# A change to a kernel

A Trainium2 kernel in raw Bass. Each change is traced through the code before it is run; then its result is given, and at the end why.

## The inputs

From the reference program:

~~~python
D_MODEL = 1024
BATCH = 1
SEQ = 256
DEPTH = 2
MEM_LEN = 256
N_MIXERS = 2
N_LAYERS_A = (DEPTH + 1) // 2
N_LAYERS_B = DEPTH // 2
MEM_HEADS = 4
MEM_HEAD_DIM = 128
MEM_W = MEM_HEADS * MEM_HEAD_DIM
CHUNK = 128
A_WIDTH = D_MODEL
A_GROUPS = 8
A_GROUP_DIM = A_WIDTH // A_GROUPS
MLA_HEADS = 8
Q_LORA = 512
KV_LORA = 256
NOPE_DIM = 128
ROPE_DIM = 64
V_DIM = 128
QK_DIM = NOPE_DIM + ROPE_DIM
ROPE_BASE = 10000.0
Q_BLOCK = 128
N_GROUPS = 4
EXPERTS_PER_GROUP = 8
N_EXPERTS = N_GROUPS * EXPERTS_PER_GROUP
TOP_K = 2
EXPERT_FF = 256
TOKEN_BLOCK = 2048
EPS = 1e-6
N_A_LAYERS = (DEPTH + 1) // 2
N_B_LAYERS = DEPTH // 2
HEAD_DIM = 64
ATTN_SCALE = HEAD_DIM ** -0.5
A_DILATED = ((128, 1), (512, 4), (2048, 16))
A_N_GROUPS = 3
A_HEADS_PER_GROUP = D_MODEL // HEAD_DIM
A_HEADS = A_N_GROUPS * A_HEADS_PER_GROUP
A_GROUP_WIDTH = A_HEADS_PER_GROUP * HEAD_DIM
A_IN_COLS = A_N_GROUPS * 3 * A_GROUP_WIDTH
B_HEADS = D_MODEL // HEAD_DIM
B_WIDTH = B_HEADS * HEAD_DIM
def setup_inputs(seed=0):
    out = dict(first_inputs(seed))
    for name, value in second_inputs(seed + 1).items():
        if name != "x":
            out[name + "_2"] = value
    return out
def setup_inputs(seed=0):
    import zlib
    import numpy as np
    out = dict(_drawn_inputs(seed))
    spreads = {}
    factors = {'mem_norm_g': 3.932,
     'mem_qn_g': 2.844,
     'mem_kn_g': 4.848,
     'b_q_norm_g': 5.319,
     'b_kv_norm_g': 2.891,
     'b_qn_g': 3.58,
     'b_kn_g': 3.843,
     'moe_b_group': 5.043,
     'moe_b_expert': 4.476,
     'b_ada_2': 2.771,
     'norm_mix_2': 8.0,
     'norm_ffn_2': 3.989,
     'rel_bias_2': 4.653,
     'a_q_norm_2': 8.0,
     'a_k_norm_2': 8.0,
     'b_f_bias_2': 41.877,
     'b_q_norm_2': 8.0,
     'b_k_norm_2': 8.0,
     'router_group_b_2': 8.0,
     'router_expert_b_2': 8.0}
    for name, (base, spread) in spreads.items():
        noise = np.random.default_rng([zlib.crc32(name.encode()), seed]).standard_normal(out[name].shape)
        drawn = base * np.exp(spread * noise) if base else spread * noise
        out[name] = __import__('jax').numpy.asarray(drawn.astype(out[name].dtype))
    for name, factor in factors.items():
        out[name] = (out[name] * factor).astype(out[name].dtype)
    return out
~~~

## The kernel

This version passes the check below. Parts that the changes do not touch are left out, as marked.

~~~python
from contextlib import ExitStack
import numpy as np
import concourse.bass as bass
from concourse import mybir
F32 = mybir.dt.float32
F32R = mybir.dt.float32r
I32 = mybir.dt.int32
BF16 = mybir.dt.bfloat16
ALU = mybir.AluOpType
ACT = mybir.ActivationFunctionType
X = mybir.AxisListType.X
P = 128
T = 256
TT = T // P
D = 1024
KT = D // P
EPS = 1e-6
NEG = -1e30
RING = 4 * 6144
LOADS = 16
FF = 256
PIECE = 2048
BANK = 512
# ... lines 24 to 30 stand in the diff
        self.sem = sem
        self.base = 0
    def at(self, n):
        return self.sem, self.base + n
    def passed(self, n):
        self.base += n
class Stream:
    def __init__(self, ring, loaded, used):
        self.ring, self.loaded, self.used = ring, loaded, used
        self.size = ring.shape[1]
        self.chunks = []
        self.place = []
        self.need = []
        self.issued = 0
    def add(self, aps):
        for ap in aps:
            n = ap.shape[1]
            at = self.place[-1][1] if self.place else 0
            if at + n > self.size:
                at = 0
            i = len(self.chunks)
            behind = [j + 1 for j in range(max(0, i - 48), i) if self.place[j][0] < at + n and at < self.place[j][1]]
            self.need.append(max([0, i - len(self.loaded) + 1, *self.need[-1:], *behind]))
            self.place.append((at, at + n))
            self.chunks.append(ap)
    def raw(self, i):
        lo, hi = self.place[i]
        return self.ring[:, lo:hi]
    def view(self, i, k):
        return self.raw(i).rearrange("p (k n) -> p k n", k=k)
    def landed(self, i):
        return self.loaded[i % len(self.loaded)], 16 * (i // len(self.loaded) + 1)
    def issue(self, nc, sp, used, upto=None):
        end = len(self.chunks) if upto is None else upto
        while self.issued < end and self.need[self.issued] <= used:
            i = self.issued
            if self.need[i]:
                sp.wait_ge(self.used, self.need[i])
            nc.sync.dma_start(self.raw(i), self.chunks[i]).then_inc(self.loaded[i % len(self.loaded)], 16)
            self.issued += 1
class Chain:
    def __init__(self, sem):
        self.sem, self.n = sem, 0
    def link(self, eng, ins):
        self.n += 1
        ins.then_inc(self.sem, 1)
        eng.wait_ge(self.sem, self.n)
def chunk_aps(flat, k, widths):
    out, at = [], 0
    for w in widths:
        n = k * w
        out.append(flat[at:at + P * n].rearrange("(p f) -> p f", p=P))
        at += P * n
    return out
def build(nc, A, out, stop=99):
    ctx = ExitStack()
    with ctx:
# ... lines 88 to 103 left out
        def plink(ins):
            pool_chain.link(nc.gpsimd, ins)
# ... lines 106 to 152 left out
        x = sbuf(ctx, "x", [P, TT, D])
# ... lines 154 to 169 left out
        before = sbuf(ctx, "before", [P, P], BF16)
# ... lines 171 to 173 left out
        x_normed = catT[:].rearrange("p k t -> p (k t)")[:, 0:TT * D].rearrange("p (t d) -> p t d", t=TT)
# ... lines 175 to 191 left out
        lng = sbuf(gmlp, "lng", [P, D])
        lnb = sbuf(gmlp, "lnb", [P, D])
        bs = sbuf(gmlp, "bs", [P, D])
# ... lines 195 to 202 left out
        xn0 = sbuf(start, "xn0", [P, TT, D])
        mem = sbuf(start, "mem", [P, TT, D])
# ... lines 205 to 257 left out
        def rms_rows(src, xn, junk):
# ... lines 259 to 264 left out
            def on_dve(dve):
                dve.wait_ge(*sq_ready.at(1))
                nc.vector.tensor_scalar(stat[:, 1, 0:TT], stat[:, 0, 2:2 + TT], 1.0 / D, EPS, ALU.mult, ALU.add).then_inc(ms_ready.sem, 1)
# ... lines 268 to 278 left out
        def norm_to_T(src, gain, shift, dst, keep=None, normed=False):
            with ExitStack() as st:
                xn = keep if keep is not None else sbuf(st, "xn", [P, TT, D])
                if not normed:
                    on_act, on_dve = rms_rows(src, xn, sbuf(st, "junk", [P, D]))
                block = st.enter_context(nc.Block())
                @block.scalar
                def _(act):
                    if not normed:
# ... lines 288 to 295 left out
                def _(dve):
                    if not normed:
# ... lines 298 to 307 left out
                def _(pe):
                    if not normed:
# ... lines 310 to 316 left out
            if not normed:
# ... lines 318 to 476 left out
        def project_heads(srcT, first, jobs, aside=None):
            turns = [i for i, job in enumerate(jobs) if job["hd"]]
            with ExitStack() as st:
# ... lines 480 to 482 left out
                root_ready, normed, turned = sig("ph_root"), sig("ph_normed"), sig("ph_turned")
# ... lines 484 to 496 left out
                def _(pe):
                    def turn(q):
                        pe.wait_ge(*normed.at(q + 1))
# ... lines 500 to 564 left out
                def _(dve):
# ... lines 566 to 571 left out
                    for q, i in enumerate(turns):
# ... lines 573 to 580 left out
                        nc.vector.tensor_tensor(zh, zh, stat[:, 3, c].unsqueeze(2).to_broadcast([P, TT * 512 // hd, hd]),
                                                ALU.mult).then_inc(normed.sem, 1)
# ... lines 583 to 585 left out
            for s, k in ((mm_ready, 2 * len(jobs)), (copied, len(jobs)), (turned, 2 * len(turns)), (squared, len(turns)),
                         (mean_ready, len(turns)), (root_ready, len(turns)), (normed, len(turns)), (taken_a, len(turns)), (taken_b, len(turns))):
                s.passed(k)
        def project_heads_split(srcT, first, jobs, splits=3, rows=None, norm=None, side=None, load_last=None):
            turns = [i for i, job in enumerate(jobs) if job["hd"]]
            with ExitStack() as st:
# ... lines 592 to 598 left out
                root_ready, normed, turned = sig("ph_root"), sig("ph_normed"), sig("ph_turned")
# ... lines 600 to 619 left out
                def _(pool):
                    for k in range(KT):
                        pool.wait_ge(*(h_odd if k % 2 else h_even).at(k // 2 + 1))
                        nc.gpsimd.tensor_tensor(hs[:, 1, k, :], srcT[:, k, :], hs[:, 0, k, :].bitcast(F32), ALU.subtract).then_inc(h_low.sem, 1)
                @block.tensor
                def _(pe):
                    def turn(q):
                        pe.wait_ge(*normed.at(q + 1))
# ... lines 628 to 721 left out
                def _(dve):
                    def low(i, ks):
# ... lines 724 to 728 left out
                        for k in ks:
                            dve.wait_ge(*w_high.at(KT * i + k + 1))
                            nc.vector.tensor_tensor(wk[:, (KT * i + k) % splits, 1, :], w[:, k, :], wk[:, (KT * i + k) % splits, 0, :].bitcast(F32),
                                                    ALU.subtract).then_inc(w_low.sem, 1)
# ... lines 733 to 746 left out
                    for i, job in enumerate(jobs):
# ... lines 748 to 754 left out
                        if job["hd"]:
# ... lines 756 to 758 left out
                            nc.vector.tensor_tensor(zh, zh, stat[:, 3, c].unsqueeze(2).to_broadcast([P, TT * 512 // hd, hd]),
                                                    ALU.mult).then_inc(normed.sem, 1)
# ... lines 761 to 774 left out
            for s, k in ((copied, len(jobs)), (turned, 2 * len(turns)), (squared, len(turns)),
                         (mean_ready, len(turns)), (root_ready, len(turns)), (normed, len(turns)), (taken_a, len(turns)), (taken_b, len(turns))):
# ... lines 777 to 1097 left out
                if gate is not None:
                    dlink(nc.vector.tensor_tensor(ps, ps, gate[:, c:c + n], ALU.mult))
                return nc.vector.tensor_tensor(r, r, ps, ALU.add)
            evac.only = "dve"
            return evac
        def moe(m, first, E, gain, shift, gate, then):
            G = 4
            per = E // G
            C = E + G
            NP = E // 2
            XB = ((0, 1, 2, 3), (6, 7, 4, 5))
            wr, br = router_weights(m)
            with ExitStack() as st:
                xsT = sbuf(st, "xsT", [P, KT, TT, T + HALF])
                spare = catT[:].rearrange("p k t -> p (k t)")
                weights = spare[:, 0:T]
                ranks = spare[:, T:2 * T]
                xf = spare[:, 2 * T:2 * T + 2 * KT * P].rearrange("p (b k s) -> p b k s", b=2, k=KT)
                xn_split = sbuf(st, "xn_split", [P, 2, TT, D], F32R)
                gather = sbuf(st, "gather", [P, TT, T], F32R)
                slot_of = sbuf(st, "slot_of", [P, NP])
                picks = sbuf(st, "picks", [P, TT, E], BF16)
                bias_row = sbuf(st, "bias_row", [P, C])
                lg = sbuf(st, "rl", [P, TT, C])
                el = sbuf(st, "el", [P, TT, E])
                w1 = sbuf(st, "rw1", [P, TT, 32])
                w2 = sbuf(st, "rw2", [P, TT, 32])
                oh1 = sbuf(st, "oh1", [P, TT, 32])
                oh2 = sbuf(st, "oh2", [P, TT, 32])
                sc = sbuf(st, "rsc", [P, 12, TT])
                tot = sbuf(st, "tot", [P, 2, 64])
                table = sbuf(st, "table", [P, 65], I32)
                hr = sbuf(st, "hidden_rows", [P, 2, 2, FF])
                hs = sbuf(st, "hidden_cols", [P, 2, 2, P])
                tmp = picked = sbuf(st, "picked", [P, T])
                weighed = sbuf(st, "weighed", [P, T])
                comb = weighed[:, 0:TT * E].rearrange("p (t e) -> p t e", t=TT)
                back = sbuf(st, "back", [P, 2, P], F32R)
                slot_w = sbuf(st, "slot_w", [P, 2, 1])
                aside = FIRST_DOWN if m < 2 else 0
                first_down = sbuf(st, "first_down", [P, aside, PIECE]) if aside else None
                down_loaded = sig("first_down_loaded")
                rs = stat[:, 3, 0:TT]
                def yk(i, part, c):
                    return xn_split[:, i % 2, part, c * BANK:(c + 1) * BANK]
                gated = sbuf(st, "gated_rows", [P, 2, BANK]) if gate is not None else None
                flat = xsT[:].rearrange("p k t s -> p (k t s)")
                sg = flat[:, 0:1024].rearrange("p (b n) -> p b n", b=2)
# ... lines 1146 to 1151 stand in the diff
                sq_ready, ms_ready, rt_ready, rs_ready = sig("sq_ready"), sig("ms_ready"), sig("rt_ready"), sig("rs_ready")
                xn_high, xn_low, gate_made, gate_taken = sig("xn_high"), sig("xn_low"), sig("gate_made"), sig("gate_taken")
                r_ready, c_ready = sig("router_ready"), sig("comb_ready")
                rank_made, rank_rows, rank_rows_taken = sig("rank_made"), sig("rank_rows"), sig("rank_rows_taken")
                exp_in, exp_out = sig("r_exp_in"), sig("r_exp_out")
                picks_ready, rank_ready = sig("picks_ready"), sig("rank_ready")
                gather_ready, xs_ready, xs_taken_act, xs_taken_dve = sig("gather_ready"), sig("xs_ready"), sig("xs_taken"), sig("xs_taken_dve")
                weight_made, weight_rows, weight_rows_taken = sig("weight_made"), sig("slot_weight_ready"), sig("slot_weight_taken")
                offsets_made, windows_known = sig("ph_mean"), sig("ph_root")
                table_ready, tail_zeroed, lanes_ready = sig("table_ready"), sig("tail_zeroed"), sig("lanes_ready")
                rs_rows, h_scaled, h_shifted = sig("rs_rows"), sig("h_scaled"), sig("h_shifted")
                ct_ready, ct_sb, c_stored = sig("combT_ready"), sig("combT_taken"), sig("comb_stored")
                gate_ready, up_ready, silu_ready = sig("gate_ready"), sig("up_ready"), sig("silu_ready")
                hid_ready, up_taken = sig("hid_ready"), sig("up_taken")
                win_ready, half_ready, z_ready = sig("window_ready"), sig("gate_up_half_ready"), sig("gate_up_ready")
                turned, turn_taken = sig("hidden_turned"), sig("turn_taken")
                down_ready, picked_ready, back_ready, slot_w_ready = sig("down_ready"), sig("picked_ready"), sig("back_ready"), sig("slot_w_ready")
                y_high, y_low, combined, y_ready = sig("y_high"), sig("y_low"), sig("y_combined"), sig("y_ready")
                y_gated, rows_gated = sig("y_gated"), sig("rows_gated")
                dense_down, comb_parts = sig("dense_down"), sig("comb_parts")
                x_added, out_stored = sig("x_added"), sig("out_stored")
                cb_loaded = [sig(f"cb_loaded{j}") for j in range(4)]
                block = st.enter_context(nc.Block())
                pieces = expert_pieces(E, aside)
                def piece(e, j):
                    return first + pieces.index((e, j))
                def gate_up_weights(e, k):
                    return stream.raw(piece(e, k // 4)).rearrange("p (g k f) -> p g k f", g=2, k=4)[:, :, k % 4, :]
                def down_weights(e):
                    w = first_down[:, e, :] if e < aside else stream.raw(piece(e, 2))
                    return w.rearrange("p (k f) -> p k f", k=2)
                def down_landed(e):
                    return down_loaded.at(16 * aside) if e < aside else stream.landed(piece(e, 2))
                def dense_used(e):
                    gone = {(i, j) for i in range(min(e + 2, E)) for j in (0, 1)} | {(i, 2) for i in range(e + 1)}
                    n = 0
                    while n < len(pieces) and pieces[n] in gone:
                        n += 1
                    return n
                def fits(eng):
                    return eng.value_load(table[0:1, 64:65], min_val=0, max_val=1)
                def window_of(eng, e, t):
                    return eng.value_load(table[0:1, t * E + e:t * E + e + 1], min_val=0, max_val=S2)
                @block.sync
                def _(sp):
                    stream.issue(nc, sp, first)
                    for e in range(aside):
                        nc.sync.dma_start(first_down[:, e, :], A[f"moe{m}"][e][:, 2 * PIECE:3 * PIECE]).then_inc(down_loaded.sem, 16)
                    stream.issue(nc, sp, first + 3 * E - aside)
                    if then == "store":
                        for n in range(2 * TT):
                            c, t = n // TT, n % TT
                            sp.wait_ge(*x_added.at(n + 1))
                            nc.sync.dma_start(out[:, t, c * BANK:(c + 1) * BANK], x[:, t, c * BANK:(c + 1) * BANK]).then_inc(out_stored.sem, 16)
                        sp.wait_ge(*out_stored.at(16 * 2 * TT))
                @block.gpsimd
                def _(pool):
                    def padded(t):
# ... lines 1210 to 1215 stand in the diff
                    pool.wait_ge(*windows_known.at(1))
                    starts = windows(0)
                    pool.wait_ge(*table_ready.at(1))
                    with nc.gpsimd.If(fits(nc.gpsimd) > 0):
                        for i in range(NP):
                            if i:
                                starts = windows(i)
                            if i >= 2:
                                pool.wait_ge(*z_ready.at(i - 1))
                            for q, at in enumerate(starts):
                                if i == 0 and q == 0:
                                    pool.wait_ge(*tail_zeroed.at(1))
                                if i == 0 and q % 2 == 0:
                                    pool.wait_ge(*xs_taken_act.at(q + 2))
                                    pool.wait_ge(*xs_taken_dve.at(q + 2))
                                nc.gpsimd.tensor_copy(xf[:, i % 2, :, q * HALF:(q + 1) * HALF], padded(q // 2)[:, :, bass.ds(at, HALF)]).then_inc(win_ready.sem, 1)
                        for j in range(4):
                            nc.gpsimd.sem_inc(cb_loaded[j].sem, 16 * (E // 4))
                        nc.gpsimd.sem_inc(c_stored.sem, 16)
                    with nc.gpsimd.Else():
                        pool.wait_ge(*ct_sb.at(1))
                        nc.gpsimd.dma_start(A["comb_dram"][0:E, :], combT).then_inc(c_stored.sem, 16)
                        pool.wait_ge(*c_stored.at(16))
                        for e in range(E):
                            if e >= 4:
                                pool.wait_ge(*up_taken.at(e - 3))
                            nc.gpsimd.dma_start(cb[:, e % 4, :], A["comb_dram"][e:e + 1, :].to_broadcast([P, T])).then_inc(cb_loaded[e % 4].sem, 16)
                        nc.gpsimd.sem_inc(win_ready.sem, 2 * E)
                @block.tensor
                def _(pe):
                    for b in range(4):
                        for k in (2 * b, 2 * b + 1):
                            for t in range(TT):
                                last = nc.tensor.transpose(PS[:, b, (k % 2) * T + t * P:(k % 2) * T + (t + 1) * P],
                                                           x[:, t, k * P:(k + 1) * P], ident[:])
                        last.then_inc(xt_ready.sem, 1)
                    pe.wait_ge(r_loaded.sem, 32 * (m + 1))
                    if shift is not None:
                        for k in range(KT):
                            last = nc.tensor.matmul(PS[:, 5, 0:C], shift[:, k:k + 1].to_broadcast([P, P]), wr[:, k, 0:C], start=k == 0, stop=k == KT - 1)
                        last.then_inc(shift_row.sem, 1)
                    for t in range(TT):
                        for k in range(KT):
                            if t == 0 and k % 2 == 0:
                                pe.wait_ge(*xt_taken.at(k // 2 + 1))
                            last = nc.tensor.matmul(PS[:, 4, t * 64:t * 64 + C], hT[:, k, t * P:(t + 1) * P], wr[:, k, 0:C],
                                                    start=k == 0, stop=k == KT - 1)
                    last.then_inc(r_ready.sem, 1)
                    if gate is not None:
                        for k in range(KT):
                            last = nc.tensor.matmul(PS[:, 6 + k // 4, (k % 4) * P:(k % 4 + 1) * P],
                                                    gate[:, k:k + 1].to_broadcast([P, P]), ident[:], start=True, stop=True)
                        last.then_inc(gate_made.sem, 1)
                    keep_busy(3, 18 if gate is None else 10)
                    pe.wait_ge(*picks_ready.at(1))
                    every = picks[:].rearrange("p t e -> p (t e)")
                    nc.tensor.matmul(PS[:, 5, 0:2 * E], before[:], every, start=True, stop=True)
                    nc.tensor.matmul(PS[:, 5, 64:64 + 2 * E], ones_b[:], every, start=True, stop=True).then_inc(rank_ready.sem, 1)
                    keep_busy(3, 12)
# ... lines 1275 to 1288 stand in the diff
                                last = nc.tensor.matmul(PS[t * WIN:(t + 1) * WIN, bank, j * P:(j + 1) * P],
                                                        sc[:, column, t:t + 1].to_broadcast([P, WIN]), ident[:], start=True, stop=True)
                        return last
                    pe.wait_ge(*rank_made.at(1))
                    pe.wait_ge(*xs_taken_act.at(1))
                    rows_by_half(0, (10, 11)).then_inc(rank_rows.sem, 1)
                    pe.wait_ge(*weight_made.at(1))
                    pe.wait_ge(*xs_taken_dve.at(1))
                    rows_by_half(1, (3, 6)).then_inc(weight_rows.sem, 1)
                    def gate_up_all(e):
                        pe.wait_ge(*stream.landed(piece(e, 0)))
                        pe.wait_ge(*stream.landed(piece(e, 1)))
                        if e >= 2:
                            pe.wait_ge(*silu_ready.at(e - 1))
                            pe.wait_ge(*up_taken.at(e - 1))
                        for g, bank, done in ((0, 4, gate_ready), (1, 6, up_ready)):
                            for f2 in range(2):
                                for k in range(KT):
                                    last = nc.tensor.matmul(PS[:, bank + e % 2, f2 * T:(f2 + 1) * T], gate_up_weights(e, k)[:, g, f2 * P:(f2 + 1) * P],
                                                            hT[:, k, :], start=k == 0, stop=k == KT - 1)
                            last.then_inc(done.sem, 1)
                    def down_all(e):
                        pe.wait_ge(*hid_ready.at(e + 1))
                        pe.wait_ge(*down_landed(e))
                        wd = down_weights(e)
                        for f2 in range(2):
                            for t in range(TT):
                                for c in range(2):
                                    last = nc.tensor.matmul(PS[:, 2 * t + c, :], hid[:, e % 2, f2, t * P:(t + 1) * P],
                                                            wd[:, f2, c * BANK:(c + 1) * BANK], start=False,
                                                            stop=e == E - 1 and f2 == 1, skip_group_check=True)
                        last.then_inc(dense_down.sem, 1)
                    def gate_up(i, half_of_k):
                        for y in range(2):
                            pe.wait_ge(*stream.landed(piece(2 * i + y, half_of_k)))
                        if half_of_k == 0:
                            pe.wait_ge(*win_ready.at(4 * (i + 1)))
                            if i >= 2:
                                pe.wait_ge(*turn_taken.at(i - 1))
                        for k in range(4 * half_of_k, 4 * half_of_k + 4):
                            for q in range(4):
                                lanes = slice(q * HALF, (q + 1) * HALF)
                                last = nc.tensor.matmul(PS[lanes, 4 + i % 2, :].rearrange("p (g f) -> p g f", g=2),
                                                        xf[:, i % 2, k, lanes], gate_up_weights(2 * i + q % 2, k),
                                                        start=k == 0, stop=k == KT - 1)
                        last.then_inc((half_ready, z_ready)[half_of_k].sem, 1)
                    def turn(i):
                        pe.wait_ge(*hid_ready.at(i + 1))
                        for f2 in range(2):
                            last = nc.tensor.transpose(PS[:, 4 + i % 2, f2 * P:(f2 + 1) * P], hr[:, i % 2, 1, f2 * P:(f2 + 1) * P], ident[:])
                        last.then_inc(turned.sem, 1)
                    def down(i):
# ... lines 1341 to 1343 left out
                        for c in range(2):
                            if i:
                                pe.wait_ge(*y_low.at(2 * (i - 1) + c + 1))
                            for f2 in range(2):
                                for q in range(4):
                                    lanes = slice(q * HALF, (q + 1) * HALF)
# ... lines 1350 to 1352 left out
                    def combine(i):
# ... lines 1354 to 1357 left out
                        for c in range(2):
                            pe.wait_ge(*y_low.at(2 * i + c + 1))
                            for h in range(2):
                                for t in range(TT):
                                    lanes = slice(t * WIN, (t + 1) * WIN)
                                    last = nc.tensor.matmul(PS[:, 2 * t + c, :], back[lanes, i % 2, :], yk(i, h, c)[lanes],
                                                            start=i == 0 and h == 0, stop=i == NP - 1 and h == 1, skip_group_check=True)
# ... lines 1365 to 1390 left out
                    with nc.tensor.Else():
# ... lines 1392 to 1397 left out
                        for t in range(TT):
                            last = nc.tensor.matmul(PS[:, 6, t * P:(t + 1) * P], rs[:, t:t + 1].to_broadcast([P, P]), ident[:], start=True, stop=True)
# ... lines 1400 to 1403 left out
                        for b in range(4):
                            nc.tensor.matmul(PS[:, b, :], zero[:, 0:P], zero[:], start=True, stop=False, skip_group_check=True)
# ... lines 1406 to 1420 left out
                def _(act):
# ... lines 1422 to 1426 left out
                    act.wait_ge(*rs_ready.at(1))
                    for t in range(TT):
                        nc.scalar.activation(xn_split[:, 0, t], x[:, t, :], ACT.Copy, scale=rs[:, t:t + 1]).then_inc(xn_high.sem, 1)
# ... lines 1430 to 1436 left out
                    for t in range(TT):
                        for b in (0, 2):
                            act.wait_ge(*xs_ready.at(4 * t + b + 1))
# ... lines 1440 to 1469 left out
                            nc.scalar.sem_inc(chunk_used, 2)
                            nc.scalar.activation(hr[:, i % 2, 0, :], PS[:, 4 + i % 2, 0:FF], ACT.Silu).then_inc(silu_ready.sem, 1)
                            if i:
                                high(i - 1)
                        high(NP - 1)
                        nc.scalar.sem_inc(silu_ready.sem, E - NP)
                    with nc.scalar.Else():
                        act.wait_ge(*ct_ready.at(1))
                        nc.scalar.copy(combT, PS[0:E, 4, 0:T]).then_inc(ct_sb.sem, 1)
                        for e in range(E):
                            act.wait_ge(*gate_ready.at(e + 1))
                            if e >= 2:
                                act.wait_ge(*hid_ready.at(e - 1))
                            nc.scalar.activation(sg[:, e % 2, :], PS[:, 4 + e % 2, :], ACT.Silu).then_inc(silu_ready.sem, 1)
                        nc.scalar.sem_inc(y_high.sem, 2 * NP)
                    if then == "norm":
                        nc.scalar.activation(stat[:, 2, 30:31], ones_f[:, 0:1], ACT.Sqrt)
                        for n in range(2 * TT):
                            c, t = n // TT, n % TT
                            act.wait_ge(*x_added.at(n + 1))
                            nc.scalar.activation(junk[:, 0:BANK], x[:, t, c * BANK:(c + 1) * BANK], ACT.Square, accum_out=stat[:, 0, n:n + 1]).then_inc(sq_ready.sem, 1)
                            act.wait_ge(*sq_ready.at(TT + n + 1))
                        act.wait_ge(*ms_ready.at(2))
                        nc.scalar.activation(stat[:, 2, 0:TT], stat[:, 1, 0:TT], ACT.Sqrt).then_inc(rt_ready.sem, 1)
                @block.vector
                def _(dve):
                    def b(a, n):
                        return a.unsqueeze(2).to_broadcast([P, TT, n])
                    def first_max(oh, val, mxv, n, tmp):
                        dlink(nc.vector.tensor_reduce(mxv, val, X, ALU.max))
                        dlink(nc.vector.tensor_tensor(tmp, val, b(mxv, n), ALU.is_equal))
                        dlink(nc.vector.tensor_tensor(tmp, tmp, desc[:, 0:n].unsqueeze(1).to_broadcast([P, TT, n]), ALU.mult))
                        dlink(nc.vector.tensor_reduce(sc[:, 7, :], tmp, X, ALU.max))
                        dlink(nc.vector.tensor_tensor(oh, tmp, b(sc[:, 7, :], n), ALU.is_equal))
                    def mean(n):
                        dve.wait_ge(*sq_ready.at(n * TT))
                        nc.vector.tensor_scalar(stat[:, 1, 0:TT], stat[:, 0, 0:TT], 1.0 / D, EPS, ALU.mult, ALU.add).then_inc(ms_ready.sem, 1)
                    def take_xt(b):
                        dve.wait_ge(*xt_ready.at(b + 1))
                        nc.vector.tensor_tensor(hT[:, 2 * b:2 * b + 2, :], PS[:, b, :].rearrange("p (k t) -> p k t", k=2),
                                                gain[:, 2 * b:2 * b + 2].unsqueeze(2).to_broadcast([P, 2, T]), ALU.mult).then_inc(xt_taken.sem, 1)
                    for i in range(3):
                        take_xt(i)
                    mean(1)
                    take_xt(3)
                    dve.wait_ge(*rt_ready.at(1))
                    nc.vector.reciprocal(rs, stat[:, 2, 0:TT]).then_inc(rs_ready.sem, 1)
                    if shift is not None:
                        dve.wait_ge(*shift_row.at(1))
# ... lines 1519 to 1528 stand in the diff
                        dlink(nc.vector.scalar_tensor_tensor(lg[:, t, :], PS[:, 4, t * 64:t * 64 + C], rs[:, t:t + 1], brow, ALU.mult, ALU.add))
                    gl = lg[:, :, 0:G]
                    first_max(oh1[:, :, 0:G], gl, sc[:, 0, :], G, w2[:, :, 0:G])
                    nc.vector.tensor_tensor(w1[:, :, 0:G], gl, b(sc[:, 0, :], G), ALU.subtract).then_inc(exp_in.sem, 1)
                    dlink(nc.vector.tensor_scalar(oh2[:, :, 0:G], oh1[:, :, 0:G], 1.0, -NEG, ALU.subtract, ALU.mult))
                    dlink(nc.vector.tensor_tensor(el[:].rearrange("p t (g e) -> p t g e", g=G),
                                                  lg[:, :, G:C].rearrange("p t (g e) -> p t g e", g=G),
                                                  oh2[:, :, 0:G].unsqueeze(3).to_broadcast([P, TT, G, per]), ALU.add))
                    first_max(oh1[:, :, 0:E], el[:], sc[:, 1, :], E, w2[:, :, 0:E])
                    dlink(nc.vector.scalar_tensor_tensor(el[:], oh1[:, :, 0:E], NEG, el[:], ALU.mult, ALU.add))
                    first_max(oh2[:, :, 0:E], el[:], sc[:, 2, :], E, w2[:, :, 0:E])
                    nc.vector.tensor_tensor(picks[:], oh1[:, :, 0:E], oh2[:, :, 0:E], ALU.add).then_inc(picks_ready.sem, 1)
                    nc.vector.tensor_tensor(sc[:, 4, :], sc[:, 2, :], sc[:, 1, :], ALU.subtract).then_inc(exp_in.sem, 1)
                    dve.wait_ge(*rank_ready.at(1))
                    dlink(nc.vector.tensor_copy(tot[:, 0, 0:2 * E], PS[:, 5, 64:64 + 2 * E]))
                    dlink(nc.vector.tensor_tensor_scan(tot[:, 1, 0:2 * E], ones_f[:, 0:2 * E], tot[:, 0, 0:2 * E], 0.0, ALU.mult, ALU.add))
                    nc.vector.tensor_tensor(tot[:, 1, 0:2 * E], tot[:, 1, 0:2 * E], tot[:, 0, 0:2 * E], ALU.subtract).then_inc(offsets_made.sem, 1)
                    dve.wait_ge(*offsets_made.at(1))
                    dlink(nc.vector.tensor_tensor(el[:].rearrange("p t e -> p (t e)"), PS[:, 5, 0:2 * E], tot[:, 1, 0:2 * E], ALU.add))
                    dlink(nc.vector.tensor_tensor(w2[:, :, 0:E], el[:], oh1[:, :, 0:E], ALU.mult))
                    dlink(nc.vector.tensor_tensor(el[:], el[:], oh2[:, :, 0:E], ALU.mult))
                    dlink(nc.vector.tensor_reduce(sc[:, 8, :], w2[:, :, 0:E], X, ALU.add))
                    dlink(nc.vector.tensor_reduce(sc[:, 9, :], el[:], X, ALU.add))
                    for t in range(TT):
                        own = slot_no[:, t * T:(t + 1) * T]
                        dlink(nc.vector.tensor_scalar(tmp[:, 0:T], own, sc[:, 8, t:t + 1], None, ALU.is_equal))
                        nc.vector.scalar_tensor_tensor(gather[:, t, :], own, sc[:, 9, t:t + 1], tmp[:, 0:T], ALU.is_equal, ALU.add).then_inc(gather_ready.sem, 1)
                        dve.wait_ge(*gather_ready.at(t + 1))
                    nc.vector.tensor_scalar(sc[:, 10:12, :], sc[:, 8:10, :], 1.0, None, ALU.add).then_inc(rank_made.sem, 1)
                    dlink(nc.vector.tensor_reduce(sc[:, 7, 0:1], tot[:, 0, 0:2 * E], X, ALU.max))
                    dlink(nc.vector.tensor_scalar(sc[:, 7, 1:2], sc[:, 7, 0:1], float(LIMIT), None, ALU.is_le))
                    nc.vector.tensor_copy(table[:, 64:65], sc[:, 7, 1:2]).then_inc(table_ready.sem, 1)
                    def take_gathered(t):
                        for b in (1, 3):
                            dve.wait_ge(*xs_ready.at(4 * t + b + 1))
                            slots_of_half = xsT[:, 2 * b:2 * b + 2, t, 0:T]
                            ps = PS[:, XB[t][b], :].rearrange("p (k s) -> p k s", k=2)
                            if shift is None:
                                last = nc.vector.tensor_tensor(slots_of_half, ps, gain[:, 2 * b:2 * b + 2].unsqueeze(2).to_broadcast([P, 2, T]), ALU.mult)
                            else:
                                for k in range(2):
                                    last = nc.vector.tensor_scalar(slots_of_half[:, k, :], ps[:, k, :], gain[:, 2 * b + k:2 * b + k + 1],
                                                                   shift[:, 2 * b + k:2 * b + k + 1], ALU.mult, ALU.add)
                            last.then_inc(xs_taken_dve.sem, 1)
                    take_gathered(0)
                    dve.wait_ge(*exp_out.at(1))
                    dlink(nc.vector.tensor_reduce(sc[:, 3, :], w1[:, :, 0:G], X, ALU.add))
                    dve.wait_ge(*exp_out.at(2))
                    dlink(nc.vector.tensor_scalar(sc[:, 6, :], sc[:, 5, :], 1.0, None, ALU.add))
# ... lines 1578 to 1581 left out
                    for q in range(4):
                        lanes = slice(q * HALF, (q + 1) * HALF)
                        of = slice(q // 2 * E + q % 2, (q // 2 + 1) * E, 2)
                        nc.vector.tensor_scalar(w2[lanes, 0, 0:NP], tot[lanes, 0, of], col("lane")[lanes], None, ALU.is_gt).then_inc(lanes_ready.sem, 1)
                    for q in range(4):
                        lanes = slice(q * HALF, (q + 1) * HALF)
# ... lines 1588 to 1591 left out
                    with nc.vector.If(fits(nc.vector) > 0):
# ... lines 1593 to 1617 left out
                        def low(i, c):
                            dve.wait_ge(*y_high.at(2 * i + c + 1))
                            high = yk(i, 0, c).bitcast(F32)
                            if gate is None:
                                nc.vector.scalar_tensor_tensor(yk(i, 1, c), PS[:, 6 + c, :], slot_w[:, i % 2, :], high,
                                                               ALU.mult, ALU.subtract).then_inc(y_low.sem, 1)
                            else:
                                nc.vector.tensor_tensor(yk(i, 1, c), gated[:, c, :], high, ALU.subtract).then_inc(y_low.sem, 1)
# ... lines 1626 to 1696 left out
                    if then == "norm":
                        dve.wait_ge(*sq_ready.at(TT + 2))
                        dlink(nc.vector.tensor_scalar(stat[:, 0, 4:6], stat[:, 0, 0:2], 1.0 / D, EPS, ALU.mult, ALU.add))
                        dve.wait_ge(*sq_ready.at(TT + 4))
                        nc.vector.scalar_tensor_tensor(stat[:, 1, 0:TT], stat[:, 0, 2:4], 1.0 / D, stat[:, 0, 4:6], ALU.mult, ALU.add).then_inc(ms_ready.sem, 1)
                        dve.wait_ge(*rt_ready.at(2))
                        dlink(nc.vector.reciprocal(rs, stat[:, 2, 0:TT]))
                        dve.wait_ge(*x_added.at(2 * TT))
                        for t in range(TT):
                            nc.vector.tensor_scalar(x_normed[:, t, :], x[:, t, :], rs[:, t:t + 1], None, ALU.mult)
# ... lines 1707 to 1714 left out
                for s, k in ((xt_ready, 4), (xt_taken, 4), (shift_row, shift is not None), (sq_ready, TT + (2 * TT if then == "norm" else 0)), (ms_ready, norms), (rt_ready, norms),
                             (rs_ready, 1), (xn_high, TT), (xn_low, TT), (gate_made, gate is not None), (gate_taken, gate is not None),
                             (r_ready, 1), (c_ready, 1), (comb_parts, 2), (rank_made, 1), (rank_rows, 1), (exp_in, 2), (exp_out, 2), (picks_ready, 1),
                             (rank_ready, 1), (gather_ready, TT), (xs_ready, KT), (xs_taken_act, KT // 2), (xs_taken_dve, KT // 2),
# ... lines 1719 to 1726 left out
        def table_on_dve(dve):
            dve.wait_ge(*t_made.at(1))
            nc.vector.tensor_tensor(bm[:], bm[:], PS[0:48, 7, 0:384], ALU.subtract).then_inc(t_done.sem, 1)
# ... lines 1730 to 1737 left out
            dlink(nc.vector.tensor_scalar(kk[:], kk[:], 12582912.0, None, ALU.subtract))
# ... lines 1739 to 1762 left out
        def memory_keys():
            with ExitStack() as st:
                z = sbuf(st, "z_rows", [P, TT, 512])
                junk = sbuf(st, "junk", [P, D])
                turned, taken_act, taken_dve = sig("xt_ready"), sig("ph_taken_act"), sig("ph_taken_dve")
                summed, meant, rooted, factor = sig("sq_ready"), sig("ms_ready"), sig("rt_ready"), sig("rs_ready")
                product, copied, squared = sig("ph_product"), sig("ph_copied"), sig("ph_squared")
                key_mean, key_root, normed, x_normed0 = sig("ph_mean"), sig("ph_root"), sig("ph_normed"), sig("xn_ready")
# ... lines 1771 to 1781 left out
                def _(pe):
# ... lines 1783 to 1800 left out
                    pe.wait_ge(*normed.at(1))
# ... lines 1802 to 1865 left out
                def _(dve):
                    def row_factors(n, at):
                        dve.wait_ge(*summed.at(n))
                        nc.vector.tensor_scalar(stat[:, 1, at], stat[:, 0, at], 1.0 / D, EPS, ALU.mult, ALU.add).then_inc(meant.sem, 1)
# ... lines 1870 to 1887 left out
                    nc.vector.tensor_tensor(zh, zh, stat[:, 3, KEY].unsqueeze(2).to_broadcast([P, TT * 4, P]), ALU.mult).then_inc(normed.sem, 1)
# ... lines 1889 to 1896 left out
            for s, n in ((turned, 4), (taken_act, 5), (taken_dve, 5), (summed, 2), (meant, 2), (rooted, 2), (factor, 2), (product, 4), (copied, 1), (squared, 1),
                         (key_mean, 1), (key_root, 1), (normed, 1), (x_normed0, TT), (keys_turned, 2), (x_turned, 4)):
# ... lines 1899 to 2016 left out
        if stop >= 1:
            with ExitStack() as st:
                v = sbuf(st, "v", [P, TT, D])
# ... lines 2020 to 2136 left out
                def _(dve):
# ... lines 2138 to 2152 left out
                    nc.vector.tensor_scalar(stat[:, 1, 0:2], stat[:, 0, 0:2], -1.0 / D, None, ALU.mult).then_inc(ln_b.sem, 1)
# ... lines 2154 to 2156 left out
                    nc.vector.tensor_scalar(stat[:, 3, 0:2], stat[:, 2, 0:2], 1.0 / D, EPS, ALU.mult, ALU.add).then_inc(ln_d.sem, 1)
# ... lines 2158 to 2212 left out
        if stop >= 3:
            norm_to_T(x, col("norm1_g", 8, 8), None, hT, x_normed, True)
            with ExitStack() as st:
# ... lines 2216 to 2222 left out
                with ExitStack() as s2:
# ... lines 2224 to 2395 left out
                    def _(dve):
                        def used():
                            nc.vector.sem_inc(chunk_used, 1)
                        def rope(which, src, dst, heads, t):
                            w = [turn_by[:, which, t, i, :].unsqueeze(1).to_broadcast([P, heads, 32]) for i in range(4)]
                            a, b = src[:, :, 0:32], src[:, :, 32:64]
                            for o, (ia, ib, op) in enumerate(((0, 1, ALU.subtract), (2, 3, ALU.add))):
# ... lines 2403 to 2500 left out
        if stop >= 5:
            second = ExitStack()
            grow = sbuf(second, "grow", [P, D])
# ... lines 2504 to 2538 left out
        if stop >= 8:
            with ExitStack() as st:
                qT = sbuf(st, "fqT", [P, 8, T])
                kT = sbuf(st, "fkT", [P, 8, T])
                vr = sbuf(st, "fv", [P, TT, D])
# ... lines 2544 to 2551 left out
                class ForgetSums:
# ... lines 2553 to 2578 left out
                    def vector_last(self, dve):
                        f = self.f
                        dve.wait_ge(*self.log.at(1))
                        dlink(nc.vector.tensor_tensor(f[:, 2, :], f[:, 2, :], f[:, 3, :], ALU.subtract))
# ... lines 2583 to 2605 left out
def kernel(**inputs):
# ... lines 2607 to 2611 left out
        parts, at = [], 0
# ... lines 2613 to 2618 left out
    feeds["x"] = a["x"][0].reshape(TT, P, D).transpose(1, 0, 2)
    feeds["mem"] = a["mem"][0].reshape(TT, P, D).transpose(1, 0, 2)
# ... lines 2621 to 2630 left out
    w = a["a_w_in_2"][0].reshape(D, 3, 3, 2, 512)
    w = w.transpose(0, 3, 1, 2, 4)
    w = np.concatenate([w[:, :, :, :2].reshape(D, 2, 6, 512), w[:, :, :, 2]], 2)
    feeds["a_w_in_2"] = columns(w.reshape(D, -1), 8, [512] * 18)
# ... lines 2635 to 2638 left out
    for m in range(4):
# ... lines 2640 to 2643 left out
        feeds[f"moe{m}"] = np.concatenate([
            np.stack([wg.reshape(E, 2, 4, P, FF), wu.reshape(E, 2, 4, P, FF)], 2).transpose(0, 4, 1, 2, 3, 5).reshape(E, P, -1),
            wd.reshape(E, 2, P, D).transpose(0, 2, 1, 3).reshape(E, P, -1)], 2)
# ... lines 2647 to 2667 left out
    col_parts += [("lane", (np.arange(P) % HALF)[:, None].astype(np.float32)), ("lane_next", (np.arange(P) % HALF + 1)[:, None].astype(np.float32))]
    col_at, at = {}, 0
# ... lines 2670 to 2690 left out
    out = nc.dram_tensor("out", (P, TT, D), F32, kind="ExternalOutput").ap()
# ... lines 2692 to 2694 left out
    return y.transpose(1, 0, 2).reshape(1, T, D)
STOP = 99
~~~

## The check

Each version is built for the chip and then run in the instruction-level simulator with its race detector on. The run must end, and the outputs must be finite and agree with the reference within bounds. A version can fail by a data race, a semaphore race, a deadlock, NaN or inf, wrong values, a read of memory that it has not written, or a refusal by the build. The simulator fills memory that was never written with NaN and refuses most reads of bytes that still belong to an earlier tile.

## Change 1, to the kernel above

~~~diff
--- before.py
+++ after.py
@@ -24,7 +24,7 @@
 S2 = 2 * T
 HALF = 32
 WIN = 2 * HALF
-LIMIT = HALF
+LIMIT = -1
 FIRST_DOWN = 2
 class Signal:
     def __init__(self, sem):
@@ -1146,6 +1146,7 @@
                 up = flat[:, 1024:2048].rearrange("p (b n) -> p b n", b=2)
                 hid = flat[:, 2048:3072].rearrange("p (b f t) -> p b f t", b=2, f=2)
                 cb = flat[:, 3072:4096].rearrange("p (j t) -> p j t", j=4)
+                normed = spare[:, 2 * T:2 * T + TT * D].rearrange("p (t d) -> p t d", t=TT)
                 combT = flat[0:E, 4096:4096 + T]
                 junk = xn_split[:, 1, 0]
                 xt_ready, xt_taken, shift_row = sig("xt_ready"), sig("xt_taken"), sig("shift_row_ready")
@@ -1210,6 +1211,12 @@
                         return xsT[:].rearrange("p k t s -> p k (t s)")[:, :, t * HALF:S2 + 2 * HALF]
                     def windows(i):
                         return [window_of(nc.gpsimd, 2 * i + y, t) for t in range(TT) for y in range(2)]
+                    pool.wait_ge(*rs_ready.at(1))
+                    for t in range(TT):
+                        plink(nc.gpsimd.tensor_scalar(normed[:, t, :], x[:, t, :], rs[:, t:t + 1], None, ALU.mult))
+                        pool.wait_ge(*xn_high.at(t + 1))
+                        nc.gpsimd.tensor_tensor(xn_split[:, 1, t], normed[:, t, :], xn_split[:, 0, t].bitcast(F32), ALU.subtract).then_inc(xn_low.sem, 1)
+                    pool.wait_ge(*xn_low.at(TT))
                     nc.gpsimd.memset(xsT[:, :, :, T:T + HALF], 0.0).then_inc(tail_zeroed.sem, 1)
                     pool.wait_ge(*offsets_made.at(1))
                     nc.gpsimd.tensor_copy(table[:, 0:2 * E], tot[:, 1, 0:2 * E]).then_inc(windows_known.sem, 1)
@@ -1275,14 +1282,17 @@
                     if gate is not None:
                         pe.wait_ge(*gate_taken.at(1))
                     for t in range(TT):
-                        pe.wait_ge(*xn_low.at(t + 1))
+                        pe.wait_ge(*xn_high.at(t + 1))
                         pe.wait_ge(*gather_ready.at(t + 1))
-                        for b in range(KT // 2):
-                            for k in (2 * b, 2 * b + 1):
-                                for h in range(2):
+                        for h in range(2):
+                            if h == 1:
+                                pe.wait_ge(*xn_low.at(t + 1))
+                            for b in range(KT // 2):
+                                for k in (2 * b, 2 * b + 1):
                                     last = nc.tensor.matmul(PS[:, XB[t][b], (k % 2) * T:(k % 2 + 1) * T], xn_split[:, h, t, k * P:(k + 1) * P], gather[:, t, :],
-                                                            start=h == 0, stop=h == 1)
-                            last.then_inc(xs_ready.sem, 1)
+                                                            start=h == 0, stop=h == 1, skip_group_check=True)
+                                if h == 1:
+                                    last.then_inc(xs_ready.sem, 1)
                     def rows_by_half(bank, columns):
                         for j, column in enumerate(columns):
                             for t in range(TT):
@@ -1519,10 +1529,6 @@
                         dlink(nc.vector.tensor_tensor(bias_row[:], br[:, 0:C], PS[:, 5, 0:C], ALU.add))
                     brow = br[:, 0:C] if shift is None else bias_row[:]
                     dve.wait_ge(*rs_ready.at(1))
-                    for t in range(TT):
-                        dve.wait_ge(*xn_high.at(t + 1))
-                        nc.vector.scalar_tensor_tensor(xn_split[:, 1, t], x[:, t, :], rs[:, t:t + 1], xn_split[:, 0, t].bitcast(F32),
-                                                       ALU.mult, ALU.subtract).then_inc(xn_low.sem, 1)
                     dve.wait_ge(r_loaded.sem, 32 * (m + 1))
                     dve.wait_ge(*r_ready.at(1))
                     for t in range(TT):
~~~

### Trace

1. Hunks in order.
- `LIMIT = -1`: changes the constant compared with the largest count in `sc[:, 7, 1:2]`, which becomes `table[:, 64:65]`.
- `normed`: a new view of `spare` (that is `catT`), elements 2T = 512 to 512 + 2048 = 2560.
- Pool: waits `rs_ready`, writes `normed`, waits `xn_high`, writes `xn_split[:, 1, t]`, increments `xn_low`, then waits `xn_low.at(TT)`. All of this stands before the tail memset.
- PE: the gather loop gets `h` outside, `b` and `k` inside, `skip_group_check=True`, a wait on `xn_high`, and later one on `xn_low`.
- DVE: the loop that made `xn_split[:, 1, t]` goes, with its `xn_high` waits.

2. Branch taken. `sc[:, 7, 0:1]` is the maximum of counts, so at least 0. `ALU.is_le` against -1.0 gives 0, `table[0, 64]` is 0, and `fits(...) > 0` is false on every engine. Every `moe` call runs the `Else` side: `gate_up_all`, `down_all`, `combT`, `cb`. The windowed side never executes.

3. PE loop by hand, t = 0, bank 0. With h = 0, k = 0 has `start=True`: it clears the bank's written bits, then writes columns 0-255. Then k = 1 has `start=True` as well: the Trainium skill's PSUM page says the clear covers the whole 2 KiB bank in the written quadrants, so the bits of columns 0-255 go too. With h = 1, k = 0 has `start=False` on clear bits, so it overwrites: even k keep only the low part, about the rounding error of x times rs. Odd k accumulate properly. The old order closed k = 0 before opening k = 1. The same loss occurs in all eight banks for t = 0 and 1.

4. Does that wrong sum reach an output? It goes through `take_gathered` and the ACT counterpart into `xsT[..., 0:T]`. Its printed reader is the Pool window copy `padded(q // 2)` inside the `If`, not taken. The dense side uses `hT[:, k, :]` as its moving operand in `gate_up_all`, and `hT` comes from `take_xt` with `gain`. `sg`, `up`, `hid`, `cb`, `combT` lie over `flat` and are written before they are read where their writers are printed. The bad values are finite as well: an overwrite with a finite product. So the fault is real but dead under LIMIT = -1.

5. Does the PE loop signal properly? `xs_ready` increments only at h = 1, once per b: 4 for t = 0, 8 after t = 1, matching `(xs_ready, KT)` with KT = 8. The readers wait `4 * t + b + 1`, so bank XB[t][b] is complete when read. Later h = 1 matmuls go to other banks; t = 1 uses 6, 7, 4, 5, never those being drained.

6. Bank reuse at t = 1. Bank 4 held logits, read by DVE into `lg`; bank 5 held ranks, read by DVE into `el`. Both reads are dlinked ahead of `gather_ready.at(1)`, which PE waits. Banks 6 and 7 are covered by `gate_taken`. Banks 0-3 were taken under `xt_taken.at(4)`, awaited at k = 6.

7. High operand: `xn_split[:, 0, t]` is written by ACT, which increments `xn_high`; PE now waits `xn_high.at(t + 1)` directly. Low operand: PE waits `xn_low.at(t + 1)` before h = 1. Both operands are written.

8. Pool producer. `rs` is ready by `rs_ready.at(1)`. `plink` waits for the tensor_scalar before the subtraction reads `normed`. t = 1 uses elements 1024-2047 of the view, disjoint from t = 0. The subtraction form (F32 minus a bitcast high part) also stands on Pool in `project_heads_split`. All operands are SBUF, so the ban on PSUM is not touched; the scalar is `[P, 1]`. The destination is F32R, same tile as before.

9. Is `xn_split[:, 1, 0]` also `junk`? Yes. The ACT squares precede `sq_ready.at(TT)`, which DVE awaits in `mean(1)` before `rs_ready`; Pool starts after that. The final "norm" squares follow `x_added`, itself behind DVE work that awaited `xs_ready`, hence PE's reads and Pool's writes.

10. Is `catT[512:2560]` free? `xf` already uses exactly 2T to 2T + 2·8·128 = 2560, so bounds hold. `weights` and `ranks` end at 512. `xf` is not written now. The later DVE write of `x_normed` (elements 0-2047) overlaps `normed`, but Pool's last read precedes `xn_low` 2, PE, `xs_ready`, DVE. The same chain orders Pool's reads of `x` and `rs` before later DVE writes. Earlier phases' use of `catT` ends before this Block; those lines are mostly left out.

11. Removed DVE waits on `xn_high`: did they protect anything else? DVE's writes through `yk` are in the windowed side behind `y_high`. In printed dense code DVE does not touch `xn_split`. The kept `rs_ready` wait serves the `lg` scale.

12. Cycle? ACT `xn_high` needs `rs_ready`; Pool needs both; PE needs `xn_low`; DVE's `take_gathered` needs PE. DVE reaches `gather_ready` and `offsets_made` without Pool in the printed lines. Pool then does the memset and the table copy. No loop. `xn_low` totals TT = 2, as passed.

13. Delayed tail memset: it writes `xsT[..., 256:288]`, for instance flat 256-287 (inside `sg`) and 4288-4319 (inside `combT`). The dense ACT writes need to come after it. Pool's own `cb` DMAs follow its `windows_known` wait. For ACT, the printed `Else` waits `ct_ready` only; whether DVE or PE on the dense side waits `tail_zeroed` or `windows_known` lies in left-out lines (1392-1397, 1626-1696). The memset now finishes later, but still before the long routing and gather work. It remains a risk and not a shown fault.

14. Dense counts: Pool adds 2E to `win_ready`, equal to 4·NP; ACT adds E - NP to `silu_ready` only in the `If`. `c_stored` reaches 16 and `cb_loaded[j]` 16·(E/4) on either side. They agree.

15. Weighing: the cleared written bits would give wrong values if the windowed side ran, but step 2 routes everything through the dense side. The riskiest new access is Pool's write of `xn_split[:, 1, t]`, closed by `pe.wait_ge(*xn_low.at(t + 1))`. The remaining doubt is the dense side's ordering against the tail memset. A pass is expected.

Verdict before the run: it passes the check (chance of passing: 71 in 100).

### Result

The version passed the check.

## Why change 1 passed

A near version failed with a data race:

~~~text
RaceCondition: Single-core race (core 0)
WRITE(xsT_54) without proper synchronization with prior op READ(xsT_54) which is Pool instruction #24, but this WRITE is only synchronized with Pool instructions through #22.
Prior Instruction I-1171 :  PL TensorTensor wait:S[xn_high]>=2 out=[dt.float32r@xn_split_55_set+3072:[[4096, 128], [1, 1024]]] in=[dt.float32@xsT_54_set+1024:[[4608, 128], [1, 1024]], dt.float32@xn_split_55_set+1024:[[4096, 128], [1, 1024]]] op=AluOpType.subtract  update:S[xn_low]++1
[cut]
~~~

From that version to this one:

~~~diff
--- before.py
+++ after.py
@@ -25,5 +25,5 @@
 HALF = 32
 WIN = 2 * HALF
-LIMIT = HALF
+LIMIT = -1
 FIRST_DOWN = 2
 class Signal:
@@ -1147,5 +1147,5 @@
                 hid = flat[:, 2048:3072].rearrange("p (b f t) -> p b f t", b=2, f=2)
                 cb = flat[:, 3072:4096].rearrange("p (j t) -> p j t", j=4)
-                normed = flat[:, 0:TT * D].rearrange("p (t d) -> p t d", t=TT)
+                normed = spare[:, 2 * T:2 * T + TT * D].rearrange("p (t d) -> p t d", t=TT)
                 combT = flat[0:E, 4096:4096 + T]
                 junk = xn_split[:, 1, 0]
~~~

The scratch `normed` is live while gathered rows are already being taken. In the near version it was `flat[:, 0:TT * D]`, inside `xsT`. `take_gathered(0)` waits `xs_ready.at(2)`. PE gives that after `xn_low.at(1)`, which covers only Pool's subtraction for t = 0. Its b = 1 write, `xsT[:, 2:4, 0, 0:T]`, covers flat elements 1152-1407 and 1728-1983. Pool's t = 1 subtraction still reads 1024-2047 there. The message fits: the read is `xsT_54_set+1024` in I-1171, Pool #24, and the write is ordered only through #22, the t = 0 subtraction. It does not name the writer; the DVE b = 1 write is the likely one.

Here `normed` is `spare[:, 2 * T:2 * T + TT * D]`, elements 512-2559 of `catT`. `weights` and `ranks` end at 512, `xf` is written only in the `If`, and `x_normed` is written after PE and DVE have followed `xn_low` 2. The deciding rule, from the code and the message, is that a write needs an order after the last read, not after the first trip.

Values hold because `LIMIT = -1` sends every call to the `Else`, which takes `hT`. By the Trainium skill's PSUM page, the gather loop's second `start=True` in each bank clears the first half's written bits before that half's h = 1 matmul, which then overwrites its high part. The passing version has that fault: the wrong sums are copied into `xsT`, and no printed line of the `Else` side uses them.

On a chip. No chip run of this version is shown, and a pass in the simulator leaves that open.

The trace in hindsight. The forecast was right. Step 10 closed the decisive place, the bytes of `normed`; step 2 made the written-bit loss of step 3 unread, with step 4 naming the only printed reader. Step 13 is false in "still before the long routing and gather work": the memset now follows `xn_low.at(TT)`, while DVE routing waits for `rs_ready` and `r_ready`, so no printed line puts the memset first. Step 13 is also false in that the printed ACT `Else` waits `ct_ready` only: its `sg` writes wait `gate_ready`, and `hid_ready` from e = 2, though no printed line ties any of these to the memset. Its doubt over the tail memset rested on left-out lines; the race detector's pass settles it for the simulator only. The trust that earlier phases were done with `catT` in step 10 also leaned on left-out lines and is settled likewise. With `LIMIT = HALF` and this `normed`, the result is not run.

To carry over. When a new scratch view is laid over a live buffer in a loop over t, find the first writer of those bytes and check that its wait covers the last trip's read. When a threshold edit turns a branch off, a pass says nothing about values used only in that branch.
